# A change to a kernel

A Trainium2 kernel in raw Bass. Each change is traced through the code before it is run; then its result is given, and at the end why.

## The inputs

From the reference program:

~~~python
D_MODEL = 1024
BATCH = 1
SEQ = 256
DEPTH = 1
SSM_EXPAND = 2
SSM_D_INNER = SSM_EXPAND * D_MODEL
SSM_HEAD_DIM = 64
SSM_HEADS = SSM_D_INNER // SSM_HEAD_DIM
SSM_GROUPS = 4
SSM_STATE = 128
SSM_CONV = 4
SSM_CHUNK = 128
SSM_CONV_DIM = SSM_D_INNER + 2 * SSM_GROUPS * SSM_STATE
ATT_HEADS = 16
ATT_HEAD_DIM = 64
ATT_WIDTH = ATT_HEADS * ATT_HEAD_DIM
IDX_HEADS = 8
IDX_HEAD_DIM = 64
TOPK_MAX = 256
Q_BLOCK = 128
NEG_INF = -1e30
MEM_LEN = 256
X_HEADS = 4
X_HEAD_DIM = D_MODEL // X_HEADS
MOE_GROUPS = 4
MOE_EXPERTS_PER_GROUP = 8
MOE_EXPERTS = MOE_GROUPS * MOE_EXPERTS_PER_GROUP
MOE_TOPK = 2
MOE_HIDDEN = 512
EPS = 1e-6
IN_SPLIT_SIZES = (SSM_D_INNER, SSM_CONV_DIM, SSM_HEADS,
                  ATT_WIDTH, ATT_HEAD_DIM, ATT_HEAD_DIM,
                  IDX_HEADS * IDX_HEAD_DIM, IDX_HEAD_DIM, IDX_HEADS,
                  D_MODEL, D_MODEL)
D_IN_PROJ = sum(IN_SPLIT_SIZES)
kernel_name = "hybrid_ssd_dsa_hmoe_block"
~~~

The reference program's inputs, by name, type and shape:

~~~text
x: float32 [1, 256, 1024]
mem: float32 [1, 256, 1024]
norm_mix: float32 [1, 1024]
w_in: float32 [1, 1024, 8936]
conv_w: float32 [1, 3072, 4]
conv_b: float32 [1, 3072]
dt_bias: float32 [1, 32]
a_log: float32 [1, 32]
d_skip: float32 [1, 32]
ssm_norm: float32 [1, 2048]
w_ssm_out: float32 [1, 2048, 1024]
w_att_out: float32 [1, 1024, 1024]
w_mix_out: float32 [1, 1024, 1024]
norm_x: float32 [1, 1024]
norm_mem: float32 [1, 1024]
w_xq: float32 [1, 1024, 1024]
w_xkv: float32 [1, 1024, 2048]
w_xo: float32 [1, 1024, 1024]
norm_moe: float32 [1, 1024]
w_rg: float32 [1, 1024, 4]
b_rg: float32 [1, 4]
w_re: float32 [1, 1024, 32]
b_re: float32 [1, 32]
w_e_gate: float32 [1, 32, 1024, 512]
w_e_up: float32 [1, 32, 1024, 512]
w_e_down: float32 [1, 32, 512, 1024]
norm_final: float32 [1024]
~~~

## The kernel

This version passes the check below. Parts that the changes do not touch are left out, as marked.

~~~python
import concourse.bass as bass
from concourse import mybir
from contextlib import ExitStack
F32 = mybir.dt.float32
F32R = mybir.dt.float32r
I32 = mybir.dt.int32
ACT = mybir.ActivationFunctionType
ALU = mybir.AluOpType
AXX = mybir.AxisListType.X
P = 128
SEQ, D = 256, 1024
NT = SEQ // P
KT = D // P
EPS = 1e-6
D_INNER, N_STATE, N_GROUPS, SSM_HEADS, HEAD = 2048, 128, 4, 32, 64
# ... lines 16 to 18 left out
EXPERTS, GROUPS, PER_GROUP, HID = 32, 4, 8, 512
CAP = 64
PAIRS = EXPERTS // 2
MAX_PASSES = SEQ // CAP
# ... lines 23 to 28 left out
MOE_SLOTS = 8
# ... lines 30 to 32 left out
def hybrid_block(nc, x, mem, norm_mix, w_in, conv_w, conv_b, dt_bias, a_log, d_skip, ssm_norm,
# ... lines 34 to 36 left out
    with ctx:
        def sb(name, shape, dt=F32):
            return ctx.enter_context(nc.sbuf_tensor(name, shape, dt))
        def sem(name):
            return ctx.enter_context(nc.semaphore(name))
# ... lines 42 to 48 stand in the diff
            at[region] = base + total
            total += kb * KB
        ctx.enter_context(nc.sbuf_tensor("arena", [P, (total + 64) // 4], F32))
        def place(name, shape, region, dt=F32, skip=0):
            return nc.alloc_sbuf_tensor_at(name, shape, dt, offset=at[region] + skip)
        raw_w = place("raw_w", [P, RING, UNIT], "raw")
        lo_w = place("lo_w", [P, RING, UNIT], "raw", F32R)
        hi_w = place("hi_w", [P, HI_RING, UNIT], "hi", F32R)
        zs = place("zs", [P, 16, SEQ], "zs")
        y_hi = place("y_hi", [P, 16, SEQ], "zs", F32R)
        gates = place("gates", [P, 16, SEQ], "gates")
        xdt = place("xdt", [P, NT, D_INNER], "xdt")
        ysT = place("ysT", [P, 16, SEQ], "ys")
        y_lo = place("y_lo", [P, 16, SEQ], "ys", F32R)
        bc = place("bc", [P, 8, SEQ], "bc")
        a_hi = place("a_hi", [P, 8, SEQ], "bc", F32R)
        qT = place("qT", [P, 8, SEQ], "q")
        a_lo = place("a_lo", [P, 8, SEQ], "q", F32R)
        xres = place("xres", [P, NT, D], "x")
        u_lo = place("u_lo", [P, KT, SEQ], "x", F32R)
        u_hi = place("u_hi", [P, KT, SEQ], "u", F32R)
        outb = place("outb", [P, NT, D], "ys")
        def two_halves(name, *places):
            return [place(f"{name}_{h}", [P, 2048], region, skip=kb * KB) for h, (region, kb) in enumerate(places)]
        moe_slot = [two_halves("gate_a", ("zs", 0), ("zs", 8)), two_halves("gate_b", ("gates", 0), ("gates", 8)),
                    two_halves("up_a", ("xdt", 0), ("xdt", 8)), two_halves("up_b", ("raw", 24), ("raw", 32)),
# ... lines 75 to 89 stand in the diff
        tri = sb("tri", [P, P])
        ones = sb("ones", [P, P])
        iota64 = sb("iota64", [P, CAP])
        prm = sb("prm", [P, 448])
        wr = sb("wr", [P, KT, 36])
        st = sb("st", [P, 480])
        flat_xdt = xdt[:, :, :].rearrange("p a b -> p (a b)")
        flat_ys = ysT[:, :, :].rearrange("p a b -> p (a b)")
        flat_work = work[:, :, :].rearrange("p a b -> p (a b)")
        flat_qi = qiT[:, :, :].rearrange("p a b -> p (a b)")
# ... lines 100 to 102 left out
        kxT = flat_xdt[:, 0:2048].rearrange("p (k t) -> p k t", k=KT)
        vx = memn
        xn1 = flat_ys[:, 2048:4096].rearrange("p (i d) -> p i d", i=NT)
        qxT = flat_ys[:, 0:2048].rearrange("p (k t) -> p k t", k=KT)
        xn2 = xn1
        tT = qxT
        raw = flat_work[:, 0:3 * 260].rearrange("p (n w) -> p n w", n=3)
        cacc = flat_work[:, 780:780 + 512].rearrange("p (n w) -> p n w", n=2)
        rel = flat_work[:, 1536:1536 + 1536].rearrange("p (n w) -> p n w", n=2)
        prob = work[:, 0:4, :]
        probT = work[:, 4:6, :]
        albi = flat_qi[:, 0:768].rearrange("p (h w) -> p h w", h=2)
        seg = work[:, 0:4, :]
        mdec = work[:, 4:8, :]
        ysq = flat_work[:, 3072:3072 + 512].rearrange("p (n w) -> p n w", n=2)
        pX = flat_work[:, 0:2048].rearrange("p (n w) -> p n w", n=4)
        pXT = flat_work[:, 2048:3072].rearrange("p (n w) -> p n w", n=2)
        tr_tmp = flat_work[:, 3584:4608].rearrange("p (n w) -> p n w", n=2)
        mix_tmp = flat_work[:, 512:1024].rearrange("p (n w) -> p n w", n=2)
        rs_bc = flat_work[:, 0:256]
# ... lines 123 to 125 left out
        g_mix, g_mem, g_x, g_moe = (prm[:, 136 + 8 * i:144 + 8 * i] for i in range(4))
# ... lines 127 to 133 left out
        dA = prm[:, 384:448].rearrange("p (i h) -> p i h", i=NT)
        flat_cb = cbm[:, :, :].rearrange("p a b -> p (a b)")
        cwrow = flat_cb[0:24, 0:512]
        prow = flat_cb[0:40, 768:896]
# ... lines 138 to 156 stand in the diff
        landed = [sem(f"landed{s}") for s in range(RING)]
        moe_landed = [[sem(f"moe_landed{s}_{h}") for h in range(2)] for s in range(MOE_SLOTS)]
        hi_done = sem("hi_done")
        lo_done = sem("lo_done")
# ... lines 161 to 176 left out
        xn_ready = sem("xn_ready")
# ... lines 178 to 203 left out
        gn_ms, gn_rstd = sem("gn_ms"), sem("gn_rstd")
        xs_ready, xmx_ready, xexp_done, xpn_ready, xpt_ready, xpt_evac, xo_ready, xo_evac = (
            sem(n) for n in ("xs_ready", "xmx_ready", "xexp_done", "xpn_ready", "xpt_ready", "xpt_evac",
                             "xo_ready", "xo_evac"))
# ... lines 208 to 215 stand in the diff
            sem(n) for n in ("moe_done", "f_ssq", "f_ms", "f_rstd", "f_out", "stored"))
        GATE, UP, DOWN = (0, 6), 2, 4
        steps = (["k", "ki", "tm0", "tm1"] + [f"qi{b}" for b in range(4)] + [f"bc{b}" for b in range(8)]
# ... lines 219 to 223 left out
        STEP = {s: n for n, s in enumerate(steps)}
# ... lines 225 to 231 left out
        def cols(w, c0, n):
            return w[0, :, c0:c0 + n].rearrange("(p t) n -> p t n", t=KT)
        def rows(w, half, c0):
            return w[0, 512 * half:512 * half + 512, c0:c0 + 512].rearrange("(t p) n -> p t n", p=P)
        units, LAST_STEP = [("kk", None, KT), ("tm", None, KT)], {"kk": "ki", "tm": "tm1"}
        for kind, w, c0, n in (("qi", w_in, C_QI, 2), ("bc", w_in, C_B, 4), ("xs", w_in, C_XS, 8), ("q", w_in, C_Q, 4),
# ... lines 238 to 240 left out
            for j in range(n):
# ... lines 242 to 251 left out
                else:
                    units.append((f"{kind}{j}", cols(w, c0 + 256 * j, 256), KT))
# ... lines 254 to 257 left out
        UN = {u[0]: n for n, u in enumerate(units)}
        PIECES = [[(0, C_K, HEAD), (HEAD, C_K, HEAD), (2 * HEAD, C_KI, HEAD), (3 * HEAD, C_KI, HEAD)],
                  [(SM_V, C_V, HEAD), (SM_WI, C_WI, IDX_HEADS), (SM_DT, C_DT, SSM_HEADS)]]
        def unit_len(n):
            return KT * TM_W if n == UN["tm"] else UNIT
# ... lines 263 to 283 left out
        def _(sp):
            def load_half(s, e, w, h):
                t = HID * D // P // w.shape[3]
                src = w[0:1, bass.ds(e, 1), :, :].rearrange("o e (p t) n -> p (o e t) n", p=P)
                sp.dma_start(moe_slot[s][h][:, :].rearrange("p (t n) -> p t n", t=t // 2),
                             src[:, t // 2 * h:t // 2 * h + t // 2, :])\
                    .then_inc(moe_landed[s][h], 16)
# ... lines 291 to 293 left out
            small_dmas = [(prow[0:24, :], conv_b[0, :].rearrange("(b p) -> b p", p=P)),
# ... lines 295 to 297 left out
                          (dtb, dt_bias[0:1, :].to_broadcast([P, SSM_HEADS])),
                          (alog, a_log[0:1, :].to_broadcast([P, SSM_HEADS])),
                          (g_mem, norm_mem[0, :].rearrange("(p t) -> p t", t=KT)),
                          (g_x, norm_x[0, :].rearrange("(p t) -> p t", t=KT)),
                          (g_moe, norm_moe[0, :].rearrange("(p t) -> p t", t=KT)),
# ... lines 303 to 309 left out
            sp.dma_start(g_mix, norm_mix[0, :].rearrange("(p t) -> p t", t=KT)).then_inc(gmix_in, 16)
# ... lines 311 to 333 left out
            def load_two(kind, pair, w, used, turns):
                for h in range(2):
                    sp.wait_ge(used, 2 * turns - 1 + h)
# ... lines 337 to 384 left out
        def _(pool):
# ... lines 386 to 437 left out
            for m in LOW_ON_POOL:
                pool.wait_ge(hi_done, m + 1)
                nc.gpsimd.tensor_tensor(lo_w[:, m % RING, :], raw_w[:, m % RING, :],
                                        hi_w[:, m % HI_RING, :].bitcast(F32), ALU.subtract).then_inc(lo_pool, 1)
# ... lines 442 to 455 left out
            pool.wait_ge(cb_done, N_GROUPS)
            pool.wait_ge(prm_ready, 2)
            for b in range(SSM_HEADS // 2):
                for a in range(2):
# ... lines 460 to 465 left out
                    nc.gpsimd.tensor_tensor(mdec[:, 2 * ((b + 1) % 2) + a, :], seg[:, 2 * (b % 2) + a, :],
                                            cbm[:, h // 8, :], ALU.mult).then_inc(m_ready, 1)
# ... lines 468 to 471 left out
        def _(act):
# ... lines 473 to 526 left out
            def evac(name, dst, scale=1.0, src=None):
# ... lines 528 to 532 left out
                nc.scalar.activation(dst, src, ACT.Copy, scale=scale).then_inc(evac_act, 1)
# ... lines 534 to 541 left out
            for name, d in (("k", kz), ("ki", kiz)):
# ... lines 543 to 545 left out
                nc.scalar.activation(d[64:128, 1, :], bank[n % 2][64:128, 0:SEQ], ACT.Copy).then_inc(evac_act, 1)
# ... lines 547 to 565 left out
            def conv_out(n):
                act.wait_ge(conv_done, n + 1)
                dst = bc[:, n, :] if n < 8 else ysT[:, n - 8, :]
                nc.scalar.activation(dst, cacc[:, n % 2, :], ACT.Silu).then_inc(conv_silu, 1)
# ... lines 570 to 590 left out
            def values_hi(b):
                act.wait_ge(pv_ready, b + 1)
                nc.scalar.activation(a_hi[:, b, :], bank[6 + b % 2][:, 0:SEQ], ACT.Copy).then_inc(pv_evac, 1)
# ... lines 594 to 614 left out
            def gated_hi(b):
                act.wait_ge(yg_ready, b + 1)
                nc.scalar.activation(y_hi[:, b, :], ysT[:, b, :], ACT.Copy, scale=sgain[:, b:b + 1])\
# ... lines 618 to 629 left out
            nc.scalar.activation(zs[:, :, :], zs[:, :, :], ACT.Silu).then_inc(zsilu, 1)
# ... lines 631 to 653 left out
            for b in range(8):
                split_hi_through(UN[f"so{b}"] + 2)
                if b >= 1:
                    act.wait_ge(mix_ready, b)
                    nc.scalar.activation(a_hi[:, b - 1, :], mix_tmp[:, (b - 1) % 2, :], ACT.Copy).then_inc(mix_hi, 1)
            act.wait_ge(mix_ready, 8)
            nc.scalar.activation(a_hi[:, 7, :], mix_tmp[:, 1, :], ACT.Copy).then_inc(mix_hi, 1)
# ... lines 661 to 673 left out
            for h in range(X_HEADS):
# ... lines 675 to 682 left out
                if h >= 1:
                    for c in range(2):
                        act.wait_ge(xo_ready, 2 * (h - 1) + c + 1)
                        nc.scalar.activation(a_hi[:, 2 * (h - 1) + c, :], bank[6 + c][:, 0:SEQ], ACT.Copy)\
                            .then_inc(xo_evac, 1)
            for c in range(2):
                act.wait_ge(xo_ready, 2 * (X_HEADS - 1) + c + 1)
                nc.scalar.activation(a_hi[:, 2 * (X_HEADS - 1) + c, :], bank[6 + c][:, 0:SEQ], ACT.Copy)\
# ... lines 691 to 696 stand in the diff
            nc.scalar.activation(rt[:, 96:98], rt[:, 96:98], ACT.Exp).then_inc(rexp_done, 1)
# ... lines 698 to 710 stand in the diff
                for c in range(2):
                    last = nc.scalar.activation(junk[:, 2 * i + c, :], acc_bank[i][c][:, :], ACT.Square,
                                                accum_out=st[:, 128 + 2 * i + c:129 + 2 * i + c])
                last.then_inc(f_ssq, 1)
# ... lines 715 to 718 left out
        def _(dve):
# ... lines 720 to 724 left out
            tt, ts_, stt = nc.vector.tensor_tensor, nc.vector.tensor_scalar, nc.vector.scalar_tensor_tensor
            group, split, split_groups = [0], [0], [0]
            def split_lo_through(n):
                while split[0] <= min(n, len(units) - 1):
# ... lines 729 to 734 left out
                    tt(lo_w[:, m % RING, 0:w], raw_w[:, m % RING, 0:w], hi_w[:, m % HI_RING, 0:w].bitcast(F32),
                       ALU.subtract).then_inc(lo_done, 1)
# ... lines 737 to 740 left out
            def norm_rows(n, src, dst):
# ... lines 742 to 746 left out
                for i in range(NT):
                    ts_(dst[:, i, :], src[:, i, :], st[:, c + 2 + i:c + 3 + i], None, ALU.mult).then_inc(xn_ready, 1)
            def columns_of(i, gain, hiT, loT, tiles=1):
                def low(i, q, g):
                    dve.wait_ge(tr_hi, g + 1)
                    blk = (slice(None), slice(4 * q, 4 * q + 4), slice(P * i, P * i + P))
                    tt(loT[blk], tr_tmp[:, g % 2, :].rearrange("p (k t) -> p k t", k=4), hiT[blk].bitcast(F32),
                       ALU.subtract).then_inc(tr_evac, 1)
                before = None
                for ii in range(i, i + tiles):
                    for q in range(2):
# ... lines 758 to 761 left out
                        ps = bank[2 + g % 2][:, :].rearrange("p (k t) -> p k t", k=4)
                        gb = gain[:, 4 * q:4 * q + 4].unsqueeze(2).to_broadcast([P, 4, P])
                        tt(tr_tmp[:, g % 2, :].rearrange("p (k t) -> p k t", k=4), ps, gb, ALU.mult)\
                            .then_inc(tr_gain, 1)
                        if before is not None:
# ... lines 767 to 770 left out
            def columns_f32(i, gain, dstT):
                for q in range(2):
                    g = group[0]
                    dve.wait_ge(tr_ready, g + 1)
                    tt(dstT[:, 4 * q:4 * q + 4, P * i:P * i + P],
                       bank[2 + g % 2][:, :].rearrange("p (k t) -> p k t", k=4),
                       gain[:, 4 * q:4 * q + 4].unsqueeze(2).to_broadcast([P, 4, P]), ALU.mult).then_inc(tr_evac, 1)
# ... lines 778 to 792 left out
            hb = dtb.unsqueeze(1).to_broadcast([P, NT, SSM_HEADS])
            link(tt(r, small_tm[:, :, SM_DT - SM_V:SM_DT - SM_V + SSM_HEADS], hb, ALU.add))
            link(ts_(dt, r, 0.0, None, ALU.max))
            stt(e1, dt, -2.0, r, ALU.mult, ALU.add).then_inc(dt_exp_in, 1)
# ... lines 797 to 829 left out
            def topk_round(i):
                lo, hi = ((0, 128), (128, 384))[i]
# ... lines 832 to 835 left out
            def cb_out(g):
                dve.wait_ge(cb_ready, g + 1)
                ps = bank[4 + g % 2]
                tt(cbm[:, g, 0:128], ps[:, 0:128], tri[:, :], ALU.mult)
                nc.vector.tensor_copy(cbm[:, g, 128:256], ps[:, 128:256])
                tt(cbm[:, g, 256:384], ps[:, 256:384], tri[:, :], ALU.mult).then_inc(cb_done, 1)
# ... lines 842 to 849 left out
            for n in range(24):
# ... lines 851 to 860 left out
                stt(cbuf, rb[:, 0:256], cw[:, 0, ch:ch + 1], cbuf, ALU.mult, ALU.add).then_inc(conv_done, 1)
# ... lines 862 to 867 left out
            for j in range(4):
# ... lines 869 to 872 left out
                if j == 1:
                    link(ts_(selm[:, :], isc[:, :], TAKEN, -1.0, ALU.is_equal, ALU.add))
                    stt(selm[:, :], selm[:, :], -NEG, caus[:, :], ALU.mult, ALU.add).then_inc(mask_ready, 1)
# ... lines 876 to 963 left out
            def att_gate(b):
# ... lines 965 to 968 left out
                tt(gates[:, 8 + b, :], bank[n % 2][:, 0:SEQ], gates[:, 8 + b, :], ALU.mult).then_inc(evac_dve, 1)
            for b in range(8):
                att_gate(b)
                if b == 1:
                    dve.wait_ge(ssq_mm, 16)
                    link(ts_(rs_bc, bank[2][:, 0:SEQ], 1.0 / D_INNER, EPS, ALU.mult, ALU.add))
# ... lines 975 to 983 left out
            for b in range(8):
# ... lines 985 to 993 left out
                tt(m, bank[n % 2][:, 0:SEQ], gates[:, b, :], ALU.mult).then_inc(evac_dve, 1)
# ... lines 995 to 997 left out
                tt(a_lo[:, b, :], m, a_hi[:, b, :].bitcast(F32), ALU.subtract).then_inc(mix_lo, 1)
            def residual_and_norm(prefix, nn, dst, between=None):
                split_lo_through(UN[f"{prefix}00"] + 2)
                for c in range(2):
                    for i in range(NT):
# ... lines 1003 to 1007 left out
                        if between is not None and c == 1 and i == 1:
                            between()
                        if c == 1:
# ... lines 1011 to 1015 left out
                            ts_(dst[:, i, :], xres[:, i, :], r, None, ALU.mult).then_inc(xn_ready, 1)
# ... lines 1017 to 1025 left out
            def cross_lo(h):
                for c in range(2):
                    b = 2 * h + c
                    dve.wait_ge(xo_evac, b + 1)
                    tt(a_lo[:, b, :], bank[6 + c][:, 0:SEQ], a_hi[:, b, :].bitcast(F32), ALU.subtract)\
# ... lines 1031 to 1046 left out
                nc.vector.tensor_copy(pXT[:, 0, 0:256], bank[2][:, 0:256])
                nc.vector.tensor_copy(pXT[:, 1, 0:256], bank[2][:, 256:512]).then_inc(xpt_evac, 1)
                if h >= 1:
                    cross_lo(h - 1)
# ... lines 1051 to 1063 stand in the diff
            glog = L[:, :, 0:4]
            gmx = rt[:, 72:74]
            ge = rt[:, 80:88].rearrange("p (i n) -> p i n", i=NT)
            dexp = rt[:, 96:98]
# ... lines 1068 to 1076 left out
            def over(v, n):
                return v.unsqueeze(2).to_broadcast([P, NT, n])
            def first_max(dst, src, rev, n, vmax):
                link(nc.vector.tensor_reduce(out=vmax, in_=src, axis=AXX, op=ALU.max))
                link(tt(dst, src, over(vmax, n), ALU.is_equal))
                link(tt(dst, dst, rev.unsqueeze(1).to_broadcast([P, NT, n]), ALU.mult))
# ... lines 1083 to 1085 left out
            tt(ge, glog, over(gmx, GROUPS), ALU.subtract).then_inc(rexp_in, 1)
            link(ts_(oh2[:, :, 0:4], oh_g, -1.0, -NEG, ALU.add, ALU.mult))
            link(tt(em.rearrange("p i (g e) -> p i g e", g=GROUPS),
                    L[:, :, 4:36].rearrange("p i (g e) -> p i g e", g=GROUPS),
                    oh2[:, :, 0:4].unsqueeze(3).to_broadcast([P, NT, GROUPS, PER_GROUP]), ALU.add))
            first_max(oh1, em, rev32, EXPERTS, v1)
            link(stt(em, oh1, 3 * NEG, em, ALU.mult, ALU.add))
            first_max(oh2, em, rev32, EXPERTS, v2)
            tt(dexp, v2, v1, ALU.subtract).then_inc(rexp_in, 1)
# ... lines 1095 to 1100 left out
            link(nc.vector.reciprocal(tmp2, tmp2))
            link(tt(v1, pg, tmp2, ALU.mult))
            link(tt(v2, v1, dexp, ALU.mult))
            link(tt(oh1, oh1, over(v1, EXPERTS), ALU.mult))
# ... lines 1105 to 1111 stand in the diff
            dve.wait_ge(rpos, 1)
            link(tt(pm, bank[5][:, 0:64].rearrange("p (i n) -> p i n", i=NT), msk, ALU.mult))
            link(ts_(pos_all[:, :, 0:EXPERTS], pm, -1.0, None, ALU.add))
            select(0)
            for k in range(1, MAX_PASSES):
                ts_(pos_all[:, :, EXPERTS * k:EXPERTS * k + EXPERTS], pm, -1.0 - CAP * k, None, ALU.add)
            link(nc.vector.tensor_reduce(out=rt[:, 500:501], in_=bank[5][:, 64:96], axis=AXX, op=ALU.max))
            link(ts_(rt[:, 501:502], rt[:, 500:501], CAP + 0.5, 1.0, ALU.is_gt, ALU.add))
            for k in range(2, MAX_PASSES):
                link(stt(rt[:, 501:502], rt[:, 500:501], CAP * k + 0.5, rt[:, 501:502], ALU.is_gt, ALU.add))
            ts_(n_it[:, 0:1], rt[:, 501:502], float(PAIRS), None, ALU.mult)
# ... lines 1123 to 1154 stand in the diff
                    .then_inc(f_ms, 1)
            dve.wait_ge(gainf_in, 16)
            for i in range(NT):
                dve.wait_ge(f_rstd, i + 1)
                for c in range(2):
                    last = stt(outb[:, i, 512 * c:512 * c + 512], acc_bank[i][c][:, :], st[:, 136 + i:137 + i],
# ... lines 1161 to 1163 left out
        def _(pe):
            mm, tp = nc.tensor.matmul, nc.tensor.transpose
# ... lines 1166 to 1169 left out
            def product(dst, left, right, first, last):
                mm(dst, left[0], right[0], start=first, stop=False)
                mm(dst, left[0], right[1], start=False, stop=False)
                return mm(dst, left[1], right[0], start=False, stop=last)
            u_parts, m_parts, a_parts, y_parts = (u_hi, u_lo), (u_hi, m_lo), (a_hi, a_lo), (y_hi, y_lo)
            def transposes_of(xn, i, split=True):
                pe.wait_ge(xn_ready, group[0] // 2 + 1)
                for q in range(2):
# ... lines 1178 to 1180 left out
                    for k in range(4):
                        last = tp(bank[2 + g % 2][:, P * k:P * k + P], xn[:, i, 4 * q + k::KT], ident[:, :])
# ... lines 1183 to 1192 left out
            def fm_step(name, w, c0, act_parts, nk=KT):
                b = bank_of(name)
                for k in range(nk):
                    last = product(b[:, 0:SEQ], [x[:, k, c0:c0 + P] for x in w], [x[:, k, :] for x in act_parts],
                                   k == 0, k == nk - 1)
                last.then_inc(proj_ready, 1)
            def tm_steps(prefix, c, act_parts, sem=None, halves=None):
                banks = {}
                for half in range(2):
                    w = use_unit(f"{prefix}{c}{half}")
                    if sem is not None:
# ... lines 1204 to 1220 left out
            for i in range(NT):
                b = bank_of(f"tm{i}")
                for k in range(KT):
                    last = product(b[:, 0:TM_W], [x[:, k, P * i:P * i + P] for x in u_parts],
                                   [x[:, k, :] for x in w], k == 0, k == KT - 1)
                last.then_inc(proj_ready, 1)
            pe.wait_ge(prm_in, 16 * N_PRM)
            for k in range(CONV_K):
                tp(bank[4][:, 24 * k:24 * k + 24], cwrow[:, k::CONV_K], ident[0:24, 0:24])
            tp(bank[4][:, 96:136], prow[:, :], ident[0:40, 0:40])
            mm(bank[5][:, 0:16], sel2[:, :], drow[:, :], start=True, stop=True).then_inc(prm_tr, 1)
            def indexer(b):
# ... lines 1233 to 1237 left out
                mm(bank[4][:, 0:256].rearrange("p (a s) -> p a s", a=2), qiT[:, b, 0:P], kiz[:, :, 0:P],
                   start=True, stop=True)
                mm(bank[5][:, :].rearrange("p (a s) -> p a s", a=2), qiT[:, b, P:SEQ], kiz[:, :, :],
# ... lines 1241 to 1253 left out
            for b in range(16):
# ... lines 1255 to 1257 left out
                if b == 3:
# ... lines 1259 to 1261 left out
                    mm(bank[6][:, 64:96], ones[:, :], dA[:, 0, :], start=True, stop=True).then_inc(acs_ready, 1)
# ... lines 1263 to 1282 left out
            def scores(b):
                wait_evac(pe, f"q{b}")
                if b == 0:
                    pe.wait_ge(cb_done, N_GROUPS)
# ... lines 1287 to 1397 left out
            def x_scores(h):
                for i in range(NT):
# ... lines 1400 to 1403 left out
                    for c in range(2):
                        last = mm(bank[4 + i][:, 0:256], qxT[:, 2 * h + c, P * i:P * i + P], kxT[:, 2 * h + c, :],
# ... lines 1406 to 1408 left out
            for h in range(X_HEADS):
# ... lines 1410 to 1414 left out
                for m in range(2):
                    for i in range(NT):
                        last = tp(bank[2][:, 256 * m + P * i:256 * m + P * i + P],
                                  pX[:, 2 * (h % 2) + i, P * m:P * m + P], ident[:, :])
                last.then_inc(xpt_ready, 1)
                pe.wait_ge(xpt_evac, h + 1)
                for c in range(2):
# ... lines 1422 to 1425 left out
                    for m in range(2):
                        f0 = 256 * h + P * c
                        last = mm(bank[6 + c][:, 0:SEQ], vx[:, m, f0:f0 + P], pXT[:, m, 0:256],
# ... lines 1429 to 1433 left out
            for i in range(NT):
                transposes_of(xn2, i, split=False)
                pe.wait_ge(tr_evac, 14 + 2 * i)
                for k in range(KT):
                    last = mm(bank[4][:, 36 * i:36 * i + 36], tT[:, k, P * i:P * i + P], wr[:, k, :],
                              start=(k == 0), stop=(k == KT - 1))
            last.then_inc(rl_ready, 1)
            wait_evac(pe, "xo11")
            def residual_sum(i, c):
                return mm(acc_bank[i][c][:, :], ident[:, :], xres[:, i, 512 * c:512 * c + 512], start=True,
                          stop=False, skip_group_check=True)
# ... lines 1445 to 1448 left out
            mm(bank[5][:, 0:32], tri[:, :], m_t[:, 0, :], start=True, stop=True)
            mm(bank[5][:, 32:64], ones[:, :], m_t[:, 0, :], start=True, stop=False)
            mm(bank[5][:, 32:64], tri[:, :], m_t[:, 1, :], start=False, stop=True)
# ... lines 1452 to 1486 stand in the diff
                                w = moe_slot[DOWN + a][h][:, :].rearrange("p (t n) -> p t n", t=2)
# ... lines 1488 to 1528 stand in the diff
_OUTS = [((1, 256, 1024), "float32")]
def kernel(**inputs):
    import numpy as _np
# ... lines 1532 to 1540 left out
    for i, (shape, dtype) in enumerate(_OUTS):
# ... lines 1542 to 1546 left out
~~~

## The check

Each version is built for the chip and then run in the instruction-level simulator with its race detector on. The run must end, and the outputs must be finite and agree with the reference within bounds. A version can fail by a data race, a semaphore race, a deadlock, NaN or inf, wrong values, a read of memory that it has not written, or a refusal by the build. The simulator fills memory that was never written with NaN and refuses most reads of bytes that still belong to an earlier tile.

## Change 1, to the kernel above

~~~diff
--- before.py
+++ after.py
@@ -42,7 +42,7 @@
         ctx.enter_context(nc.allow_non_contiguous_dma(reason="a few small parameter vectors"))
         KB = 1024
         sizes = (("raw", 40), ("hi", 24), ("zs", 16), ("gates", 16), ("xdt", 16), ("ys", 16), ("bc", 8), ("q", 8),
-                 ("x", 8), ("u", 8), ("work", 18))
+                 ("x", 8), ("u", 8), ("work", 18), ("misc", 20))
         base = (nc.sbuf_base + 63) // 64 * 64
         at, total = {}, 0
         for region, kb in sizes:
@@ -75,15 +75,16 @@
                     two_halves("down_a", ("raw", 0), ("raw", 8)), two_halves("down_b", ("hi", 16), ("raw", 16)),
                     two_halves("gate_c", ("bc", 0), ("q", 0)), two_halves("gate_d", ("x", 0), ("u", 0))]
         moe_buf = place("moe_buf", [P, 4096], "hi")
-        cbm = sb("cbm", [P, N_GROUPS, 384])
-        qiT = sb("qiT", [P, 4, SEQ])
-        kz = sb("kz", [P, 2, SEQ])
-        kiz = sb("kiz", [P, 2, SEQ])
+        qiT = place("qiT", [P, 4, SEQ], "misc")
+        kz = place("kz", [P, 2, SEQ], "misc", skip=4 * KB)
+        kiz = place("kiz", [P, 2, SEQ], "misc", skip=6 * KB)
+        isc, selm, dist, caus = (place(n, [P, 384], "misc", skip=8 * KB + 1536 * i)
+                                 for i, n in enumerate(("isc", "selm", "dist", "caus")))
+        cbm = place("cbm", [P, N_GROUPS, 384], "misc", skip=14 * KB)
+        xn_hi = place("xn_hi", [P, NT, KT, P], "misc", F32R)
+        xn_lo = place("xn_lo", [P, NT, KT, P], "misc", F32R, skip=8 * KB)
+        comb_all = place("comb_all", [P, NT, MAX_PASSES * EXPERTS], "misc", skip=16 * KB)
         small_tm = sb("small_tm", [P, NT, TM_W])
-        isc = sb("isc", [P, 384])
-        selm = sb("selm", [P, 384])
-        dist = sb("dist", [P, 384])
-        caus = sb("caus", [P, 384])
         work = place("work", [P, 12, 384], "work")
         m_lo = place("m_lo", [P, KT, SEQ], "work", F32R, skip=6 * KB)
         ident = sb("ident", [P, P])
@@ -138,19 +139,19 @@
         sel2 = sb("sel2", [2, P])
         drow = sb("drow", [2, 16])
         n_it = sb("n_it", [P, 3], I32)
-        pos_all = sb("pos_all", [P, NT, MAX_PASSES * EXPERTS + 2])
-        comb_all = flat_cb[:, 0:NT * (MAX_PASSES * EXPERTS + 2)].rearrange("p (i n) -> p i n", i=NT)
+        pos_all = sb("pos_all", [P, NT, MAX_PASSES * EXPERTS + 4])
         bias3 = pos_all[:, 0, 0:96].rearrange("p (k h) -> p k h", k=3)
-        xg = moe_buf[:, 0:1024].rearrange("p (k j) -> p k j", k=KT)
-        yj = moe_buf[:, 1024:2048]
+        xg = place("xg", [P, KT, 4 * CAP], "ys", skip=8 * KB)
+        y_pair_hi = place("y_pair_hi", [P, 2, 512], "hi", F32R)
+        y_pair_lo = place("y_pair_lo", [P, 2, 512], "hi", F32R, skip=4 * KB)
         hs = moe_buf[:, 2048:2560]
         hh = moe_buf[:, 2560:3072]
         hT = moe_buf[:, 3072:3584].rearrange("p (k j) -> p k j", k=4)
-        S = flat_work[:, 0:256].rearrange("p (i a j) -> p i a j", i=NT, a=2)
-        Sw = flat_work[:, 256:512].rearrange("p (i a j) -> p i a j", i=NT, a=2)
-        SwT = flat_work[:, 512:768].rearrange("p (i t) -> p i t", i=NT)
+        slot_w = moe_buf[:, 3584:3586]
+        S = place("S", [P, NT, 4, CAP], "work", F32R)
+        ST = [place(f"ST{o}", [P, NT, P], "work", F32R, skip=(2 + o) * KB) for o in range(2)]
         gain_f = flat_work[:, 1024:2048]
-        junk = moe_buf[:, 0:2048].rearrange("p (n w) -> p n w", n=4)
+        junk = place("junk", [P, 4, 512], "misc")
         rt = flat_work[:, 3072:4096]
         bank = [ctx.enter_context(nc.psum_tensor(f"bank{i}", [P, 512], F32)) for i in range(8)]
         acc_bank = [[bank[0], bank[1]], [bank[6], bank[7]]]
@@ -208,8 +209,10 @@
         rl_ready, rexp_in, rexp_done, rmask, rpos = (
             sem(n) for n in ("rl_ready", "rexp_in", "rexp_done", "rmask", "rpos"))
         route_ready = sem("route_ready")
-        m_sel, m_gath, m_xg, m_silu, m_h, m_tr, m_ht, m_st, m_y0, m_y1, m_sw = (
-            sem("moe_" + n) for n in ("sel", "gathered", "xg", "silu", "h", "transposed", "hT", "swT", "y_act", "y_dve", "sw"))
+        m_sel, m_gath, m_xg, m_silu, m_h, m_tr, m_ht, m_ts, m_st, m_yhi, m_ylo, m_sc = (
+            sem("moe_" + n) for n in ("selected", "gathered", "xg", "silu", "h", "transposed", "hT", "slots_turned", "slots_out",
+                                      "y_hi", "y_lo", "scattered"))
+        xn_hi_done, xn_lo_done = sem("xn_hi_done"), sem("xn_lo_done")
         gate_used, up_used, down_used = sem("gate_used"), sem("up_used"), sem("down_used")
         residual_in = sem("residual_in")
         moe_done, f_ssq, f_ms, f_rstd, f_out, stored = (
@@ -691,6 +694,10 @@
                     .then_inc(xo_evac, 1)
             split_hi_through(UN["xo00"] + 2)
             norm_stats_by_tile("xo", 3, xn2)
+            for i in range(NT):
+                act.wait_ge(xn_ready, 7 + i)
+                nc.scalar.activation(xn_hi[:, i, :, :], xn2[:, i, :].rearrange("p (c k) -> p k c", k=KT), ACT.Copy)\
+                    .then_inc(xn_hi_done, 1)
             act.wait_ge(rexp_in, 1)
             nc.scalar.activation(rt[:, 80:88], rt[:, 80:88], ACT.Exp).then_inc(rexp_done, 1)
             act.wait_ge(rexp_in, 2)
@@ -698,13 +705,19 @@
             act.wait_ge(xpt_ready, X_HEADS)
             act.dma_start(gain_f, norm_final.rearrange("(o d) -> o d", o=1).to_broadcast([P, D]))\
                 .then_inc(gainf_in, 16)
+            def silu_and_y_hi(n, gates_seen):
+                act.wait_ge(gate_used, gates_seen)
+                nc.scalar.activation(hs, bank[4][:, :], ACT.Silu).then_inc(m_silu, 1)
+                act.wait_ge(down_used, 2 * n + 2)
+                for c in range(2):
+                    nc.scalar.activation(y_pair_hi[:, c, :], bank[2 + c][:, :], ACT.Copy).then_inc(m_yhi, 1)
+            silu_and_y_hi(0, 2)
+            silu_and_y_hi(1, 4)
             act.wait_ge(route_ready, 1)
-            n_iter = act.value_load(n_it[0:1, 0:1], min_val=PAIRS, max_val=PAIRS * MAX_PASSES)
-            with act.Fori(0, n_iter) as i:
-                act.wait_ge(up_used, 2 * i + 2)
-                nc.scalar.activation(hs, bank[4][:, :], ACT.Silu).then_inc(m_silu, 1)
-                act.wait_ge(down_used, 2 * i + 2)
-                nc.scalar.activation(yj[:, 0:512], bank[2][:, :], ACT.Copy).then_inc(m_y0, 1)
+            n_twice = act.value_load(n_it[0:1, 2:3], min_val=PAIRS // 2, max_val=PAIRS // 2 * MAX_PASSES)
+            with act.Fori(1, n_twice) as j:
+                for o in range(2):
+                    silu_and_y_hi(2 * j + o, 4 * j + 2 * o + 2)
             warm_sqrt()
             for i in range(NT):
                 act.wait_ge(moe_done, i + 1)
@@ -1051,13 +1064,19 @@
             cross_lo(X_HEADS - 1)
             residual_and_norm("xo", 3, xn2, lambda: columns_f32(0, g_moe, tT))
             columns_f32(1, g_moe, tT)
-            iota_b = iota64[:, :].unsqueeze(1).to_broadcast([P, 2, CAP])
-            def select(col):
+            iota_b = iota64[:, :].unsqueeze(1).to_broadcast([P, 4, CAP])
+            def select(turn):
                 for i in range(NT):
-                    pc = pos_all[:, i, bass.ds(col, 2)].unsqueeze(2).to_broadcast([P, 2, CAP])
+                    pc = pos_all[:, i, bass.ds(4 * turn, 4)].unsqueeze(2).to_broadcast([P, 4, CAP])
                     last = tt(S[:, i, :, :], iota_b, pc, ALU.is_equal)
                 last.then_inc(m_sel, 1)
+            def rows_lo(i):
+                dve.wait_ge(xn_hi_done, i + 1)
+                tt(xn_lo[:, i, :, :], xn2[:, i, :].rearrange("p (c k) -> p k c", k=KT), xn_hi[:, i, :, :].bitcast(F32),
+                   ALU.subtract).then_inc(xn_lo_done, 1)
             L = rt[:, 0:72].rearrange("p (i n) -> p i n", i=NT)
+            for i in range(NT):
+                rows_lo(i)
             dve.wait_ge(rl_ready, 1)
             link(tt(L, bank[4][:, 0:72].rearrange("p (i n) -> p i n", i=NT),
                     brt.unsqueeze(1).to_broadcast([P, NT, 36]), ALU.add))
@@ -1105,7 +1124,6 @@
             link(tt(oh2, oh2, over(v2, EXPERTS), ALU.mult))
             link(tt(cmb, oh1, oh2, ALU.add))
             nc.vector.memset(pos_all[:, :, MAX_PASSES * EXPERTS:], -1000.0)
-            nc.vector.memset(comb_all[:, :, MAX_PASSES * EXPERTS:], 0.0)
             for k in range(MAX_PASSES):
                 last = nc.vector.tensor_copy(comb_all[:, :, EXPERTS * k:EXPERTS * k + EXPERTS], cmb)
             link(last)
@@ -1123,32 +1141,43 @@
             ts_(n_it[:, 2:3], rt[:, 501:502], float(PAIRS // 2), None, ALU.mult)
             nc.vector.tensor_copy(n_it[:, 1:2], rt[:, 501:502]).then_inc(route_ready, 1)
             dve.wait_ge(route_ready, 1)
-            def gathered_out(n):
-                dve.wait_ge(m_gath, n)
-                for q in range(2):
-                    gb = g_moe[:, 4 * q:4 * q + 4].unsqueeze(2).to_broadcast([P, 4, P])
-                    last = tt(xg[:, 4 * q:4 * q + 4, :], bank[2 + q][:, :].rearrange("p (k j) -> p k j", k=4), gb,
-                              ALU.mult)
-                last.then_inc(m_xg, 1)
-            n_iter = dve.value_load(n_it[0:1, 0:1], min_val=PAIRS, max_val=PAIRS * MAX_PASSES)
-            gathered_out(1)
-            with dve.Fori(0, n_iter) as it:
-                dve.wait_ge(m_sel, it + 1)
-                for i in range(NT):
-                    cc = comb_all[:, i, bass.ds(2 * it, 2)].unsqueeze(2).to_broadcast([P, 2, CAP])
-                    last = tt(Sw[:, i, :, :], S[:, i, :, :], cc, ALU.mult)
-                last.then_inc(m_sw, 1)
-                dve.wait_ge(m_sw, it + 1)
-                select(2 * it + 2)
-                dve.wait_ge(m_silu, it + 1)
-                tt(hh, hs, bank[5][:, :], ALU.mult).then_inc(m_h, 1)
-                gathered_out(it + 2)
-                dve.wait_ge(m_tr, it + 1)
+            def gathered_out(turn):
+                for q in range(4):
+                    dve.wait_ge(m_gath, 4 * turn + q + 1)
+                    gb = g_moe[:, 2 * q:2 * q + 2].unsqueeze(2).to_broadcast([P, 2, 4 * CAP])
+                    tt(xg[:, 2 * q:2 * q + 2, :], bank[2 + q % 2][:, :].rearrange("p (k j) -> p k j", k=2), gb,
+                       ALU.mult).then_inc(m_xg, 1)
+            def slots_out(n, o, scattered=None):
+                dve.wait_ge(m_ts, n + 1)
+                if scattered is not None:
+                    dve.wait_ge(m_sc, scattered)
+                nc.vector.tensor_copy(ST[o][:, :, :], bank[2][:, 0:256].rearrange("p (i t) -> p i t", i=NT))
+                for a in range(2):
+                    last = nc.vector.tensor_copy(slot_w[64 * a:64 * a + 64, o:o + 1], bank[2][64 * a:64 * a + 64, 256 + a:257 + a])
+                last.then_inc(m_st, 1)
+            def pair_of_experts(n, o, turn, scattered):
+                slots_out(n, o, scattered)
+                if o == 1:
+                    select(turn + 1)
+                dve.wait_ge(m_st, n + 1)
+                dve.wait_ge(m_silu, n + 1)
+                dve.wait_ge(up_used, 2 * n + 2)
+                stt(hh, hs, slot_w[:, o:o + 1], bank[5][:, :], ALU.mult, ALU.mult).then_inc(m_h, 1)
+                dve.wait_ge(m_tr, n + 1)
                 nc.vector.tensor_copy(hT[:, :, :], bank[4][:, :].rearrange("p (k j) -> p k j", k=4)).then_inc(m_ht, 1)
-                nc.vector.tensor_copy(SwT[:, :, :], bank[5][:, 0:256].rearrange("p (i t) -> p i t", i=NT))\
-                    .then_inc(m_st, 1)
-                dve.wait_ge(down_used, 2 * it + 2)
-                nc.vector.tensor_copy(yj[:, 512:1024], bank[3][:, :]).then_inc(m_y1, 1)
+                if o == 1:
+                    gathered_out(turn + 1)
+                for c in range(2):
+                    dve.wait_ge(down_used, 2 * n + 2)
+                    dve.wait_ge(m_yhi, 2 * n + 1 + c)
+                    tt(y_pair_lo[:, c, :], bank[2 + c][:, :], y_pair_hi[:, c, :].bitcast(F32), ALU.subtract).then_inc(m_ylo, 1)
+            gathered_out(0)
+            pair_of_experts(0, 0, 0, None)
+            pair_of_experts(1, 1, 0, None)
+            n_twice = dve.value_load(n_it[0:1, 2:3], min_val=PAIRS // 2, max_val=PAIRS // 2 * MAX_PASSES)
+            with dve.Fori(1, n_twice) as j:
+                for o in range(2):
+                    pair_of_experts(2 * j + o, o, j, 2 * j + o - 1)
             for i in range(NT):
                 dve.wait_ge(f_ssq, i + 1)
                 inverse_mean(st[:, 136 + i:137 + i], st[:, 128 + 2 * i:129 + 2 * i], st[:, 129 + 2 * i:130 + 2 * i])\
@@ -1452,35 +1481,45 @@
             mm(bank[5][:, 64:96], ones[:, :], m_t[:, 0, :], start=True, stop=False)
             mm(bank[5][:, 64:96], ones[:, :], m_t[:, 1, :], start=False, stop=True).then_inc(rpos, 1)
             residual_sum(1, 1).then_inc(residual_in, 1)
-            def gather():
-                for k in range(KT):
-                    for i in range(NT):
-                        last = mm(bank[2 + k // 4][:, P * (k % 4):P * (k % 4) + P], xn2[:, i, k::KT],
-                                  S[:, i, :, :], start=(i == 0), stop=(i == NT - 1))
-                last.then_inc(m_gath, 1)
-            def first_layer(ps, slot, turns, used):
+            def gather(turn):
+                pe.wait_ge(m_sel, turn + 1)
+                for q in range(4):
+                    if q >= 2:
+                        pe.wait_ge(m_xg, 4 * turn + q - 1)
+                    for k in (2 * q, 2 * q + 1):
+                        for i in range(NT):
+                            for part in (xn_hi, xn_lo):
+                                last = mm(bank[2 + q % 2][:, 256 * (k % 2):256 * (k % 2) + 256], part[:, i, k, :], S[:, i, :, :],
+                                          start=(i == 0 and part is xn_hi), stop=(i == NT - 1 and part is xn_lo))
+                    last.then_inc(m_gath, 1)
+            def first_layer(ps, slot, o, turns, used):
                 for h in range(2):
                     for a in range(2):
                         pe.wait_ge(moe_landed[slot + a][h], 16 * turns)
                     for k in range(KT // 2 * h, KT // 2 * h + KT // 2):
                         for a in range(2):
                             w = moe_slot[slot + a][h][:, :].rearrange("p (t n) -> p t n", t=KT // 2)
-                            last = mm(ps[64 * a:64 * a + 64, :], xg[:, k, CAP * a:CAP * a + CAP],
+                            last = mm(ps[64 * a:64 * a + 64, :], xg[:, k, P * o + CAP * a:P * o + CAP * a + CAP],
                                       w[:, k % (KT // 2), :], start=(k == 0), stop=(k == KT - 1))
                     last.then_inc(used, 1)
-            def transposes_and_down(it):
-                pe.wait_ge(m_h, it + 1)
-                for k in range(4):
-                    tp(bank[4][:, P * k:P * k + P], hh[:, k::4], ident[:, :])
-                pe.wait_ge(m_sw, it + 1)
+            def slots_turned(n, o):
                 for i in range(NT):
-                    last = tp(bank[5][:, P * i:P * i + P], Sw[:, i, :, :], ident[:, :])
-                last.then_inc(m_tr, 1)
-                pe.wait_ge(m_xg, it + 2)
-                pe.wait_ge(m_ht, it + 1)
+                    tp(bank[2][:, P * i:P * i + P], S[:, i, 2 * o:2 * o + 2, :].bitcast(F32), ident[:, :])
+                for i in range(NT):
+                    last = mm(bank[2][:, 256:258], S[:, i, 2 * o:2 * o + 2, :].bitcast(F32), comb_all[:, i, bass.ds(2 * n, 2)],
+                              start=(i == 0), stop=(i == NT - 1))
+                last.then_inc(m_ts, 1)
+            def scatter(o, i, done):
+                for c in range(2):
+                    for y in (y_pair_hi, y_pair_lo):
+                        last = mm(acc_bank[i][c][:, :], ST[o][:, i, :], y[:, c, :], start=False, stop=False,
+                                  skip_group_check=True)
+                if done is not None:
+                    last.then_inc(done, 1)
+            def second_layer(n):
                 for h in range(2):
                     for a in range(2):
-                        pe.wait_ge(moe_landed[DOWN + a][h], 16 * it + 16)
+                        pe.wait_ge(moe_landed[DOWN + a][h], 16 * n + 16)
                     for c in range(2):
                         for k in (2 * h, 2 * h + 1):
                             for a in range(2):
@@ -1488,41 +1527,45 @@
                                 last = mm(bank[2 + c][64 * a:64 * a + 64, :], hT[:, k, CAP * a:CAP * a + CAP],
                                           w[:, k % 2, 512 * c:512 * c + 512], start=(k == 0), stop=(k == 3))
                     last.then_inc(down_used, 1)
-            def scatter(n, done=None):
-                pe.wait_ge(m_y0, n)
-                pe.wait_ge(m_y1, n)
-                pe.wait_ge(m_st, n)
-                for i in range(NT):
-                    for c in range(2):
-                        last = mm(acc_bank[i][c][:, :], SwT[:, i, :], yj[:, 512 * c:512 * c + 512],
-                                  start=False, stop=False, skip_group_check=True)
-                    if done is not None:
-                        last.then_inc(done, 1)
-            def pair_of_experts(it, j, odd):
-                pe.wait_ge(m_st, it)
-                pe.wait_ge(m_xg, it + 1)
-                first_layer(bank[4], GATE[odd], j + 1, gate_used)
-                scatter(it)
-                first_layer(bank[5], UP, it + 1, up_used)
-                pe.wait_ge(m_sel, it + 2)
-                gather()
-                transposes_and_down(it)
-            pe.wait_ge(m_sel, 1)
-            gather()
-            pe.wait_ge(m_xg, 1)
-            first_layer(bank[4], GATE[0], 1, gate_used)
-            first_layer(bank[5], UP, 1, up_used)
-            pe.wait_ge(m_sel, 2)
-            gather()
-            transposes_and_down(0)
-            pair_of_experts(1, 0, 1)
+            def pair_of_experts(n, o, turn, first=False):
+                if not first:
+                    pe.wait_ge(m_ht, n)
+                if o == 0:
+                    pe.wait_ge(m_xg, 4 * turn + 4)
+                first_layer(bank[4], GATE[o], o, turn + 1, gate_used)
+                if not first:
+                    pe.wait_ge(m_yhi, 2 * n)
+                    pe.wait_ge(m_ylo, 2 * n)
+                slots_turned(n, o)
+                first_layer(bank[5], UP, o, n + 1, up_used)
+                if not first:
+                    scatter(1 - o, 0, None)
+                pe.wait_ge(m_h, n + 1)
+                for k in range(4):
+                    last = tp(bank[4][:, P * k:P * k + P], hh[:, k::4], ident[:, :])
+                last.then_inc(m_tr, 1)
+                if not first:
+                    scatter(1 - o, 1, m_sc)
+                pe.wait_ge(m_st, n + 1)
+                if o == 1:
+                    gather(turn + 1)
+                    pe.wait_ge(m_xg, 4 * turn + 8)
+                pe.wait_ge(m_ht, n + 1)
+                second_layer(n)
+            pe.wait_ge(xn_lo_done, NT)
+            gather(0)
+            pair_of_experts(0, 0, 0, True)
+            pair_of_experts(1, 1, 0)
             pe.wait_ge(route_ready, 1)
             n_iter = pe.value_load(n_it[0:1, 0:1], min_val=PAIRS, max_val=PAIRS * MAX_PASSES)
             n_twice = pe.value_load(n_it[0:1, 2:3], min_val=PAIRS // 2, max_val=PAIRS // 2 * MAX_PASSES)
             with pe.Fori(1, n_twice) as j:
-                for odd in range(2):
-                    pair_of_experts(2 * j + odd, j, odd)
-            scatter(n_iter, moe_done)
+                for o in range(2):
+                    pair_of_experts(2 * j + o, o, j)
+            pe.wait_ge(m_yhi, 2 * n_iter)
+            pe.wait_ge(m_ylo, 2 * n_iter)
+            for i in range(NT):
+                scatter(1, i, moe_done)
 _INS = ["x", "mem", "norm_mix", "w_in", "conv_w", "conv_b", "dt_bias", "a_log", "d_skip", "ssm_norm",
         "w_ssm_out", "w_att_out", "w_mix_out", "norm_x", "norm_mem", "w_xq", "w_xkv", "w_xo", "norm_moe",
         "w_rg", "b_rg", "w_re", "b_re", "w_e_gate", "w_e_up", "w_e_down", "norm_final"]
~~~

### Trace

1. The diff, hunk by hunk.
 - Regions: adds "misc", 20 KiB.
 - Buffers: `qiT`, `kz`, `kiz`, `isc`, `selm`, `dist`, `caus`, `cbm` move into misc. New there are `xn_hi` (0), `xn_lo` (8 KiB) and `comb_all` (16 KiB).
 - MoE buffers: `pos_all` is 132 wide; `xg` at ys+8 KiB; `y_pair_hi/lo` at hi 0 and 4 KiB; `slot_w`; `S` and `ST` in work; `junk` in misc.
 - Semaphores: `m_ts`, `m_yhi`, `m_ylo`, `m_sc`, `xn_hi_done`, `xn_lo_done` are added; `m_sw`, `m_y0`, `m_y1` go.
 - ACT: `xn_hi` copies; silu and y halves, two pairs peeled.
 - DVE: four-expert `select`, `rows_lo`, four-part `gathered_out`, `slots_out`, a weighted `hh`.
 - PE: gather on hi/lo rows, `slots_turned` in bank 2, `scatter` one pair late.

2. Space. The removed `sb` tensors come to 6+4+2+2+6 = 20 KiB, exactly misc. In misc, `caus` ends at 8192+6144 = 14336, where `cbm` starts, and `cbm` ends at 20480. `pos_all` grows by 16 bytes. No material growth.

3. Overlays in misc. `xn_hi` covers `qiT`, `kz`, `kiz`; `xn_lo` covers the four 384-wide buffers and `cbm`'s first 2 KiB; `comb_all` covers 16 to 17 KiB. Could an old reader be live? ACT writes after `act.wait_ge(xn_ready, 7 + i)`. Four norms of two tiles give counts 7 and 8 to `xn2`, in agreement with `pe.wait_ge(tr_evac, 14 + 2 * i)`. That DVE work follows the attention, the cross attention and the xo products. Printed readers all lie behind it; some early readers are left out.

4. `xg` lies on `xn2` (both ys 8 to 16 KiB). Is `xn2` dead? Its readers are ACT's copy, DVE's `rows_lo`, and PE's transposes. `rows_lo` waits for `xn_hi_done`, PE waits for `xn_lo_done` before `gather(0)`, and `gathered_out(0)` waits for `m_gath`. The PE transposes precede that gather. Closed. `outb` is ys 0 to 8 KiB, apart.

5. Work and hi. `S` is 2*4*64*4 = 2048 bytes, the STs are 1 KiB each at 2 and 3 KiB, and `gain_f` starts at 4 KiB. In hi: y halves 0 to 8, `hs` 8, `hh` 10, `hT` 12, `slot_w` 14 KiB, `down_b` 16. No overlap.

6. Layout. `"p (c k) -> p k c"` makes `xn_hi[:, i, k, :]` the old `xn2[:, i, k::KT]`. The two k groups of a bank run one after the other; a start clears bits, not data, by the Trainium skill's PSUM page, so the first half's finished sum survives. Operands of every float32r matmul were written under an F32R name: `xn_hi`, `xn_lo`, `S`, `ST`, y halves. Transposes use `bitcast(F32)`.

7. Gather handshake, turn 0: q=0 fills bank 2, q=1 bank 3; q=2 waits `m_xg` 1, q=3 waits 2. DVE waits 1, 2, 3, 4 on `m_gath`. Turn 1: q=2 waits 5, q=3 waits 6, then PE waits `4 * turn + 8` = 8 with turn 0. DVE reaches `gathered_out(1)` after `m_tr` 2 and the hT copy, and PE has issued those transposes. Does overwriting `xg` meet a first-layer read? Both layers of pair 1 precede the gather on PE, and MATMULs complete in program order per the skill's TensorE page.

8. Pair 0. PE: gate into bank 4 after `m_xg` 4, transposes into bank 2, `bank[2][:, 256:258]`, `m_ts` 1, up into bank 5. DVE's last `gathered_out(0)` read of bank 2 is behind `m_xg` 4. DVE copies to ST[0] and slot_w, giving `m_st` 1. `hh` waits for `m_st` 1, `m_silu` 1, `up_used` 2. PE transposes after `m_h` 1, DVE makes `hT`, and `second_layer` waits for `m_st` 1 and `m_ht` 1. No circular wait.

9. Weights. Column b of the small matmul is sum over t of S[t,a,j]*comb[t,2n+b]; the copy takes 256+a for rows 64a to 64a+63, the right expert. Empty slots get zero. `stt` takes one tensor from PSUM, bank 5, which is legal. The weight applied before the linear down projection gives the same sum as one applied at scatter.

10. Pair 1. PE waits `m_ht` 1, runs gate from columns 128 up, then waits `m_yhi` 2 and `m_ylo` 2 before writing bank 2. Do ACT and DVE collide on the y banks? DVE's part c waits for `m_yhi` at 2n+1+c, so bank 2 is read by DVE only after ACT leaves it; ACT is then on bank 3. Closed. Scatter(0,·) of pair 0 follows, `m_sc` 1. `select(1)` writes `S` after `m_ts` 2, the last read of the old S; gather(1) waits `m_sel` 2.

11. Middle pair n=10 (j=5, o=0). ST[0] was last read by pair 8's scatter, run in PE's pair 9, giving `m_sc` 9; DVE waits 2j+o-1 = 9. ACT waits `gate_used` 22 = 2n+2. y halves are rewritten after `down_used` 22, behind scatter of pair 9. DVE's y_lo of pair 9 is complete, because PE waited for `m_ylo` 20 before that down layer. `hs` is rewritten after gate n, itself behind `m_ht` n, so `hh` of n-1 is finished. Bank 4's transposes come after `m_h`, which follows `m_silu`. Bank 5 is rewritten behind `m_ht` n as well.

12. Last trip. With four passes, j=31: `select(32)` reads columns 128:132, all set to -1000. `comb_all` is read at 126:128 for n=63, inside 128; the removed tail memset has no reader. With one pass, turn 8 reads 32:36, written by the k loop before `route_ready`. The final gather writes `xg` that nothing uses, and PE waits for its `m_xg`, so banks 2 and 3 are free for the down layer.

13. Tail. n_iter is even, so the last pair is in ST[1]; `scatter(1, i, moe_done)` waits `2 * n_iter` on both y semaphores. ACT's Square reads banks 0 and 1 while PE writes 6 and 7. `junk` lands on `xn_hi` after every gather. The accumulators hold bits set by `residual_sum`, so start=False adds.

14. Counters and loads. `gate_used`, `up_used`, `down_used` still rise by 2 per pair, which SP's `2 * turns - 1 + h` expects. ACT's and DVE's new `n_it[0:1, 2:3]` reads follow their `route_ready` waits. Is the removed `m_xg` wait per pair missed? For o=1 it is covered by the wait made in o=0 of that turn. Each semaphore has a single incrementing engine in the printed MoE code.

15. Weighing. No fault was found. The riskiest access is `slots_turned` writing bank 2 between the y reads and the next gather; `pe.wait_ge(m_ylo, 2 * n)` closes one side and `pe.wait_ge(m_st, n + 1)` the other. Residual risk lies in left-out early readers of the misc buffers and in the register-held loop expressions. The forecast is that the version should pass.

Verdict before the run: it passes the check (chance of passing: 84 in 100).

### Result

The version passed the check. It also gave the right result on a Trainium2 chip.

## Why change 1 passed

A near version failed with a data race:

~~~text
RaceCondition: Single-core race (core 0)
WRITE(moe_buf_82) without proper synchronization with prior op READ(y_pair_hi_97) which is PE instruction #4719, but this WRITE is only synchronized with PE instructions through #4718.
Prior Instruction I-7722 :  PE Matmult out=[dt.float32@bank6_set:[[512, 128], [1, 512]]] in=[dt.float32r@y_pair_hi_97_set:[[1024, 128], [1, 512]], dt.float32r@ST1_101_set+128:[[256, 128], [1, 128]]] start_tensor_calc=False stop_tensor_calc=False tile_size=(128, 128) tile_position=(0, 0) 
[cut]
~~~

From that version to this one:

~~~diff
--- before.py
+++ after.py
@@ -152,5 +152,5 @@
         ST = [place(f"ST{o}", [P, NT, P], "work", F32R, skip=(2 + o) * KB) for o in range(2)]
         gain_f = flat_work[:, 1024:2048]
-        junk = moe_buf[:, 0:2048].rearrange("p (n w) -> p n w", n=4)
+        junk = place("junk", [P, 4, 512], "misc")
         rt = flat_work[:, 3072:4096]
         bank = [ctx.enter_context(nc.psum_tensor(f"bank{i}", [P, 512], F32)) for i in range(8)]
@@ -1493,5 +1493,5 @@
                                           start=(i == 0 and part is xn_hi), stop=(i == NT - 1 and part is xn_lo))
                     last.then_inc(m_gath, 1)
-            def first_layer(ps, slot, turns, used):
+            def first_layer(ps, slot, o, turns, used):
                 for h in range(2):
                     for a in range(2):
@@ -1500,5 +1500,5 @@
                         for a in range(2):
                             w = moe_slot[slot + a][h][:, :].rearrange("p (t n) -> p t n", t=KT // 2)
-                            last = mm(ps[64 * a:64 * a + 64, :], xg[:, k, CAP * a:CAP * a + CAP],
+                            last = mm(ps[64 * a:64 * a + 64, :], xg[:, k, P * o + CAP * a:P * o + CAP * a + CAP],
                                       w[:, k % (KT // 2), :], start=(k == 0), stop=(k == KT - 1))
                     last.then_inc(used, 1)
@@ -1533,10 +1533,10 @@
                 if o == 0:
                     pe.wait_ge(m_xg, 4 * turn + 4)
-                first_layer(bank[4], GATE[o], turn + 1, gate_used)
+                first_layer(bank[4], GATE[o], o, turn + 1, gate_used)
                 if not first:
                     pe.wait_ge(m_yhi, 2 * n)
                     pe.wait_ge(m_ylo, 2 * n)
                 slots_turned(n, o)
-                first_layer(bank[5], UP, n + 1, up_used)
+                first_layer(bank[5], UP, o, n + 1, up_used)
                 if not first:
                     scatter(1 - o, 0, None)
~~~

The tail breaks most easily. `scatter(1, i, moe_done)` signals after tile 0, while four matmuls of tile 1 still read `y_pair_hi` and `y_pair_lo`. ACT needs only `act.wait_ge(moe_done, i + 1)` before its Squares write `junk[:, 2 * i + c, :]`. With `place("junk", [P, 4, 512], "misc")` those bytes are `xn_hi`, whose last reader is the final gather. That gather comes before the final scatter on PE, and MATMULs complete in program order by the Trainium skill's TensorE page, so `moe_done` at 1 covers it.

The near version kept `junk` at `moe_buf[:, 0:2048]`. For tile 0 it writes floats 0 to 1023, exactly `y_pair_hi`. The message fits: the reader is PE #4719, writing `bank6` (`acc_bank[1][0]`) from `ST1` +128, hence tile 1, while the writer is ordered only through #4718. The writer's instruction is cut from the message; it is likely the first Square of tile 0. The other lines of that diff give `first_layer` the column offset `P * o` into `xg`; they change which columns the odd pair reads, and neither `junk` nor its ordering.

The kernel before the change also had `junk` there and signalled per tile. It was protected by layout: `yj` was `moe_buf[:, 1024:2048]`, which only tile 1's junk touched, after `moe_done` 2; tile 0's junk fell on `xg`.

The deciding rule comes from the code and the message: a signal covers only reads up to its own instruction.

The trace in hindsight. The forecast was right. Step 13 decided it: "`junk` lands on `xn_hi` after every gather", together with ACT starting tile 0 while PE writes banks 6 and 7. It did not say why the old place on the y halves would fail, and step 15 ranked bank 2 as riskier. The recounts agree: `m_sc` 9, `gate_used` 22 and `m_xg` 8 at their waits. Steps 3 and 14 leaned on left-out early readers and on SP's left-out loads; the pass, with the right result on the chip, found no fault there.

To carry over. When a change moves a buffer onto bytes that a tail scratch tile also covers, check each slice of the scratch against readers still running after the per-tile signal that releases it.
